# A change to a kernel

A Trainium2 kernel in raw Bass. Each change is traced through the code before it is run; then its result is given, and at the end why.

## The inputs

From the reference program:

~~~python
D_MODEL = 1024
BATCH = 1
SEQ = 256
DEPTH = 2
CONV_CH = D_MODEL // 2
CONV_WIDTH = 31
DIFF_QK_DIM = 64
DIFF_V_DIM = 2 * DIFF_QK_DIM
DIFF_HEADS = D_MODEL // 256
MOBA_HEAD_DIM = 64
MOBA_HEADS = D_MODEL // 128
MOBA_BLOCK = 256
MOBA_TOPK = 3
MOBA_Q_CHUNK = 32
ATTN_Q_BLOCK = 128
D_FF = 4 * D_MODEL
ROPE_THETA = 10000.0
N_BRANCHES = 3
LN_EPS = 1e-5
NEG = -1e30
DEEPNORM_ALPHA = (2.0 * DEPTH) ** 0.25
DEEPNORM_BETA = (8.0 * DEPTH) ** -0.25
COLS_CONV = 2 * CONV_CH
COLS_DIFF_QK = 2 * DIFF_HEADS * DIFF_QK_DIM
COLS_DIFF_V = DIFF_HEADS * DIFF_V_DIM
COLS_MOBA = MOBA_HEADS * MOBA_HEAD_DIM
COLS_GATE = N_BRANCHES * D_MODEL
IN_COLS = COLS_CONV + 2 * COLS_DIFF_QK + COLS_DIFF_V + 3 * COLS_MOBA + COLS_GATE
DEPTH_2 = 1
N_HEADS = 8
HEAD_DIM = 64
ATTN_WIDTH = N_HEADS * HEAD_DIM
KV_RANK = 128
IDX_HEADS = 8
IDX_DIM = 64
TOPK_MAX = 256
Q_BLOCK = 128
CHUNK = 128
GMLP_GROUPS = 4
GMLP_GROUP_DIM = 128
GMLP_WIDTH = GMLP_GROUPS * GMLP_GROUP_DIM
NUM_BUCKETS = 32
def setup_inputs(seed=0):
    out = dict(first_inputs(seed))
    for name, value in second_inputs(seed + 1).items():
        if name != "x":
            out[name + "_2"] = value
    return out
def setup_inputs(seed=0):
    import zlib
    import numpy as np
    out = dict(_drawn_inputs(seed))
    spreads = {}
    factors = {'b_gate': 5.037,
     'conv_b': 4.14,
     'conv_ln_g': 10.295,
     'conv_ln_b': 4.185,
     'lam_q1': 5.681,
     'lam_k1': 2.8,
     'lam_q2': 3.899,
     'lam_k2': 5.542,
     'diff_subln_g': 4.717,
     'b_ff1': 3.237,
     'kv_norm_g_2': 64.0,
     'ln_v_g_2': 162.52,
     'ln_v_b_2': 63.808,
     'b_spatial_2': 143.972,
     'norm1_g_2': 3.248,
     'norm2_g_2': 16.386,
     'router_group_b_2': 20.917,
     'router_expert_b_2': 50.815,
     'final_norm_g_2': 200.0,
     'rel_bias_2': 5.256}
    for name, (base, spread) in spreads.items():
        noise = np.random.default_rng([zlib.crc32(name.encode()), seed]).standard_normal(out[name].shape)
        drawn = base * np.exp(spread * noise) if base else spread * noise
        out[name] = __import__('jax').numpy.asarray(drawn.astype(out[name].dtype))
    for name, factor in factors.items():
        out[name] = (out[name] * factor).astype(out[name].dtype)
    return out
~~~

## The kernel

This version passes the check below. Parts that the changes do not touch are left out, as marked.

~~~python
import math
from contextlib import ExitStack
import numpy as np
import concourse.bass as bass
from concourse import mybir
F32, F32R, I32 = mybir.dt.float32, mybir.dt.float32r, mybir.dt.int32
ALU, ACT, AX = mybir.AluOpType, mybir.ActivationFunctionType, mybir.AxisListType
P = 128
T = 256
TT = T // P
D = 1024
KC = D // P
BANK = 512
NEG = -1e30
LAYERS = 2
CONV_CH, CONV_W = 512, 31
CC = CONV_CH // P
PAD = CONV_W - 1
D_FF = 4 * D
FFJ = D_FF // 256
ALPHA = (2.0 * LAYERS) ** 0.25
LN_EPS = 1e-5
HD = 64
# ... lines 24 to 31 left out
U_FF = U_WO + 4
UNITS = U_FF + 2 * FFJ
RAW, SPLIT = 4, 2
# ... lines 35 to 37 left out
C_CB, C_CG, C_CBT, C_GB, C_F1 = 0, 4, 8, 12, 36
C_CW = 68
C_ALL = C_CW + CONV_W * CC
def unit_cols(u):
    return 12 * P if U_BR <= u < U_WO else UCOLS
N_HEADS, KV_RANK, TOPK, EPS = 8, 128, 64, 1e-6
# ... lines 44 to 58 left out
def raw_inc(u):
    return 48 if U_BR <= u % UNITS < U_WO else 16
# ... lines 61 to 68 stand in the diff
    shape[axis] = n
    return a.broadcast_to(shape)
def build(nc, t, out):
    ctx = ExitStack()
    with ctx:
        def sb(name, shape, dt=F32):
            return ctx.enter_context(nc.sbuf_tensor(name, shape, dt))
        def sem(name):
            return ctx.enter_context(nc.semaphore(name))
        raw = sb("raw", [P, RAW, UCOLS])
# ... lines 79 to 88 left out
        x_nat = sb("x_nat", [P, TT, D])
        lnb = sb("lnb", [P, 3, D])
        gT = sb("gT", [P, 24, T])
        cv = sb("cv", [P, CC, T])
        hpad = sb("hpad", [P, CC, PAD + T])
        rope = sb("rope", [P, 3, 512])
        E = sb("E", [P, 2, 2, T])
# ... lines 96 to 102 left out
        ident = sb("ident", [P, P])
        ones = sb("ones", [P, P])
        mask = sb("mask", [P, P])
        rot = sb("rot", [P, 4, TT, HD])
        prm_all = sb("prm_all", [P, LAYERS, C_ALL])
        prm = sb("prm", [P, C_ALL])
        gsub = sb("gsub", [P, LAYERS, P])
        linit = sb("linit", [P, 2, LAYERS])
        lamv = sb("lamv", [P, 4, LAYERS * HD])
        lams = sb("lams", [P, 2, LAYERS])
        nlam = sb("nlam", [P, LAYERS])
        row_cw = E[0:CONV_W * CC].rearrange("p s i t -> p (s i t)")[:, 0:LAYERS * P].rearrange("p (l c) -> p l c", l=LAYERS)
        row_v = pT[0:C_CW, 0:LAYERS * P].rearrange("p (l c) -> p l c", l=LAYERS)
        nm = sb("nm", [P, 2, 2])
        rs = sb("rs", [P, 2, 2])
        rr = sb("rr", [P, 4, 2])
        ss = sb("ss", [P, TT * 4])
# ... lines 120 to 122 left out
        ln_sq = sb("ln_sq", [P, TT])
        nmr = sb("nmr", [P, TT])
        nw = sb("nw", [P, 3, 8])
        junk = lamv[:, 0, :]
        ps = ctx.enter_context(nc.psum_tensor("ps", [P, 8, BANK], F32))
        ACC, PT_B, O_B, TB, UB = 0, 2, 3, 4, 5
# ... lines 129 to 166 left out
        rot_f = rot[:].rearrange("p k a d -> p (k a d)")
        slot_ids, slot_id, w_slot, most = rot_f[:, 0:CAP], rot_f[:, CAP:CAP + 1], rot_f[:, CAP + 2:CAP + 4], rot_f[:, CAP + 4:CAP + 5]
        later = pT[:, 0:P]
# ... lines 170 to 176 stand in the diff
        bsT = sb("bsT", [P, 4])
        rb = sb("rb", [P, 36])
        wdesc = sb("wdesc", [P, 8])
        rtT = lnb[0:36, 1, 0:T]
        rt = prm_all[:].rearrange("p l (r c) -> p (l r c)", r=3).rearrange("p (r a c) -> p r a c", r=6, a=TT)
        lg = prm[:, 0:TT * 36].rearrange("p (a c) -> p a c", a=TT)
# ... lines 183 to 188 stand in the diff
        sq_sum, normed, ev2, bank_d = [sem(x) for x in ("sq_sum", "normed", "ev2", "bank_d")]
        lateT_done, lateT_c, ws_masked = [sem(x) for x in ("lateT_done", "lateT_c", "ws_masked")]
        UK_T, WS_T, KV_T = 1, 2, 3
        kv_normed, ql_done, ql_c = [sem(x) for x in ("kv_normed", "ql_done", "ql_c")]
        ix_done, ix_rel, ix_sum, sel_ready, bm_ready = [sem(x) for x in ("ix_done", "ix_rel", "ix_sum", "sel_ready", "bm_ready")]
        gel_poly, gel_th, gel_out, lnv_stat, lnv_hat, lnv_out = [sem(x) for x in (
            "gel_poly", "gel_th", "gel_out", "lnv_stat", "lnv_hat", "lnv_out")]
        sp_done, sp_out, ybT_done, yb_hi, yb_lo = [sem(x) for x in ("sp_done", "sp_out", "ybT_done", "yb_hi", "yb_lo")]
        s2_done, s2_max, s2_exp, s2_prob, t2_done, t2_c, v2_done, v2_c, a2_done, a2_hi, a2_lo = [sem(x) for x in (
            "s2_done", "s2_max", "s2_exp", "s2_prob", "t2_done", "t2_c", "v2_done", "v2_c", "a2_done", "a2_hi", "a2_lo")]
        proj_b, proj_a, pm_hi, pm_lo = [sem(x) for x in ("proj_b", "proj_a", "pm_hi", "pm_lo")]
# ... lines 200 to 203 left out
        rows_in = [sem(f"rows_in{q}") for q in range(2)]
        slots_in, pos_ready, more_ready, h2_hid, h2_lod = [sem(x) for x in (
            "slots_in", "pos_ready", "more_ready", "h2_hid", "h2_lod")]
        duo_in = [sem(f"duo_in{s}") for s in range(RING)]
        duo_used, picked, gathered, gath_c, put_ready = [sem(x) for x in (
            "duo_used", "picked", "gathered", "gath_c", "put_ready")]
        th_done, g_out, he_ready, heT_done, heT_c, y_done = [sem(x) for x in (
            "th_done", "g_out", "he_ready", "heT_done", "heT_c", "y_done")]
        y_hid, y_lod, scattered = [[sem(f"{x}{h}") for h in range(2)] for x in ("y_hid", "y_lod", "scattered")]
        summed, shifted = sem("summed"), sem("shifted")
        dve_link2 = sem("dve_link2")
# ... lines 215 to 221 stand in the diff
        tile_done, ln_mean, ln_var, x_out = sem("tile_done"), sem("ln_mean"), sem("ln_var"), sem("x_out")
        rotated, roped, qk_T, qk_copied = sem("rotated"), sem("roped"), sem("qk_T"), sem("qk_copied")
        prm_cur, conv_link = sem("prm_cur"), sem("conv_link")
        csum_done, c_dev, c_sq, c_norm, c_tanh, c_silu, c_hi, c_lo = [sem(x) for x in (
            "csum_done", "c_dev", "c_sq", "c_norm", "c_tanh", "c_silu", "c_hi", "c_lo")]
        score_done, neg_max, exp_done, prob_done, inv_done = sem("score_done"), sem("neg_max"), sem("exp_done"), sem("prob_done"), sem("inv_done")
        probT_done, probT_copied, pv_done, pv_copied, moba_lo = [sem(x) for x in (
            "probT_done", "probT_copied", "pv_done", "pv_copied", "moba_lo")]
        o_normed, oT_done, oT_hid, oT_lod = sem("o_normed"), sem("oT_done"), sem("oT_hid"), sem("oT_lod")
        mixed, m_hi, m_lo = sem("mixed"), sem("m_hi"), sem("m_lo")
        ff_sq, ff_hi, ff_lo = sem("ff_sq"), sem("ff_hi"), sem("ff_lo")
        dve_link, act_link = sem("dve_link"), sem("act_link")
# ... lines 234 to 304 left out
        def latent_act(act, kind, s):
# ... lines 306 to 313 left out
            elif kind == "values":
# ... lines 315 to 317 left out
                nc.scalar.activation(o_lat, ps[:, O_B, 0:256].rearrange("p (i q) -> p i q", i=2), ACT.Copy).then_inc(v2_c, 1)
            else:
                act.wait_ge(a2_done, s + 1)
                nc.scalar.activation(br_hi[:, 0, p, a * P:(a + 1) * P], ps[:, TB, 0:P], ACT.Copy).then_inc(a2_hi, 1)
        def latent_dve(dve, kind, s):
            a, p = s // 4, s % 4
            if kind == "output":
                dve.wait_ge(a2_hi, s + 1)
# ... lines 326 to 344 stand in the diff
                    u = U_BR + c
                    sp.wait_ge(split_done, base + u + 1)
                    for b in range(3):
                        sp.dma_start(unit3(raw, u % RAW, 12, P)[:, b * CC:(b + 1) * CC, :],
                                     w_br[b][:, bass.ds(l * CC, CC), c * P:(c + 1) * P]).then_inc(raw_in[u % RAW], 16)
                for k in range(4):
                    load(base, U_WO + k, unit3(raw, (U_WO + k) % RAW, 2, D), w_o[:, bass.ds(l * KC + 2 * k, 2), :])
                def ff1(u, j):
                    load(base, u, unit3(raw, u % RAW, KC, 256), w_f1[:, bass.ds(l * KC, KC), bass.ds(j * 256, 256)])
# ... lines 354 to 410 left out
            def moe_loads(r):
                def step(p, i=None):
                    if p >= 2 or r is not None:
                        sp.wait_ge(put_ready, moe_counts(r, i)(p - 1, PAIRS, 2))
                    for e in range(2):
                        src = rows_dram[2 * p + e:2 * p + e + 1] if i is None else rows_dram[bass.ds(i * 4 + (2 * p + e), 1)]
# ... lines 417 to 424 left out
            sp.wait_ge(more_ready, 1)
            with sp.If(sp.value_load(more[0:1, 0:1]) > 0):
                with sp.Fori(0, ROUNDS - 1) as r:
                    moe_loads(r)
            for a in range(TT):
                sp.wait_ge(normed, 2 * TT + a + 1)
                sp.dma_start(out.rearrange("o (a p) d -> p (o a) d", p=P)[:, a, :], x_nat[:, a, :]).then_inc(stored, 16)
            sp.wait_ge(stored, 16 * TT)
        @block.gpsimd
# ... lines 434 to 445 stand in the diff
                pool.dma_start(dst, t[name].rearrange("o d -> (o d)").partition_broadcast(P)).then_inc(late2_in, 16)
            pool.dma_start(rb[:, 0:4], t["router_group_b_2"].rearrange("o d -> (o d)").partition_broadcast(P)).then_inc(late2_in, 16)
# ... lines 448 to 450 left out
            pool.wait_ge(xT_done, LAYERS * 8 + 4)
# ... lines 452 to 457 left out
            def bias_load(s):
# ... lines 459 to 461 left out
                src = bass.AP(z_dram, 2 * p * P * 512 + 255 - a * P, [[511, P], [P * 512, 2], [1, P * (a + 1)]])
                pool.dma_start(bias_t[:, s % 2, :, 0:P * (a + 1)], src).then_inc(bias_in[s % 2], 16)
            bias_load(0)
            for s in range(8):
# ... lines 466 to 471 left out
                nc.gpsimd.tensor_tensor(b, b, bc(selm[:, s // 4, 0:nk], 1, 2), ALU.add).then_inc(bm_ready, 1)
            pool.wait_ge(ql_done, 4)
            pool.dma_start(lnb[:, 0, :], t["final_norm_g_2"].partition_broadcast(P)).then_inc(late_in, 16)
# ... lines 475 to 477 left out
                pool.dma_start(slot_id[i * CAP:(i + 1) * CAP], t["c_slots"].rearrange("(s o) -> s o", o=1)).then_inc(slots_in, 16)
# ... lines 479 to 520 stand in the diff
                def split_hi(u):
                    arrived(u)
                    hi(base, u, unit_cols(u))
                def make_xT(k):
                    for b in range(4):
                        act.wait_ge(xT_done, l * 8 + k * 4 + b + 1)
                        nc.scalar.activation(xT_hi[:, 2 * b:2 * b + 2, :], ps[:, ACC + b, :].rearrange("p (c t) -> p c t", c=2), ACT.Copy).then_inc(xT_hid, 1)
                def squares(k):
                    for a in range(TT):
# ... lines 530 to 537 stand in the diff
                    two = bank.rearrange("p (c t) -> p c t", c=2)
                    sc = u - 10
                    if 0 <= sc < TASKS:
# ... lines 541 to 544 left out
                        for i in range(2):
                            last = nc.scalar.activation(E[:, sc % 2, i, 0:nk], score[:, i, 0:nk], ACT.Exp,
                                                        bias=nm[:, sc % 2, i:i + 1], accum_out=rs[:, sc % 2, i:i + 1])
# ... lines 548 to 550 left out
                    if u in (0, 2):
                        nc.scalar.activation(cv[:, u:u + 2, :], two, ACT.Copy, scale=0.5).then_inc(evac_a, 1)
                    elif u in (1, 3):
                        nc.scalar.activation(hpad[:, u - 1:u + 1, PAD:], two, ACT.Tanh, scale=0.5).then_inc(evac_a, 1)
# ... lines 555 to 557 left out
                    elif u >= U_GATE:
                        for c in range(2):
# ... lines 560 to 565 stand in the diff
                        nk = P * (sn % 2 + 1)
                        for i in range(2):
                            last = nc.scalar.activation(E[:, sn % 2, i, 0:nk], E[:, sn % 2, i, 0:nk], ACT.Copy, scale=rr[:, sn % 4, i:i + 1])
                        last.then_inc(prob_done, 1)
                    if u - 2 in U_QK:
                        n = U_QK.index(u - 2)
                        act.wait_ge(qk_T, l * 8 + n + 1)
                        nc.scalar.activation(qkT[:, n // 2, 2 * (n % 2):2 * (n % 2) + 2, :], ps[:, TB, :].rearrange("p (c t) -> p c t", c=2), ACT.Copy).then_inc(qk_copied, 1)
# ... lines 574 to 584 left out
                    for sv in (u - 13,) + ((TASKS - 1,) if u == U_BR - 1 else ()):
# ... lines 586 to 589 left out
                        if sv < 8:
                            nc.scalar.activation(o_nat[:, a, h, :], value, ACT.Copy, scale=rr[:, sv % 4, 0:1])
                            nc.scalar.activation(junk, value, ACT.Square, scale=rr[:, sv % 4, 0:1], accum_out=ss[:, a * 4 + h:a * 4 + h + 1]).then_inc(pv_copied, 1)
# ... lines 593 to 597 left out
                    if u == 22:
                        act.wait_ge(c_dev, l + 1)
                        nc.scalar.activation(hpad[:, :, PAD:], cv[:], ACT.Square).then_inc(c_sq, 1)
                    if u == 25:
# ... lines 602 to 608 stand in the diff
                        act.wait_ge(oT_done, l * 4 + h + 1)
                        nc.scalar.activation(br_hi[:, 1, h, :], ps[:, TB, 0:T], ACT.Copy).then_inc(oT_hid, 1)
                    if u == 27:
                        act.wait_ge(c_silu, l + 1)
                        nc.scalar.activation(br_hi[:, 0], cv[:], ACT.Copy).then_inc(c_hi, 1)
                for c in range(KC):
                    split_hi(U_BR + c + 2)
                    act.wait_ge(mixed, l * KC + c + 1)
                    nc.scalar.activation(xT_hi[:, c, :], mix[:, c % 2, 0, :], ACT.Copy, scale=0.5).then_inc(m_hi, 1)
# ... lines 618 to 638 left out
                with act.Fori(0, FFJ // 2 - 1) as i:
                    for q in range(2):
# ... lines 641 to 643 left out
                        for v in (u + 2, u + 3):
                            act.wait_ge(raw_in[v % RAW], l * RAW_INCS[v % RAW] + i * 16 + raw_count(v))
                            hi(base, v, UCOLS, i * 4)
                            if v == u + 2:
# ... lines 648 to 654 stand in the diff
                else:
                    act.wait_ge(raw_in[u % RAW], i * 48 + split_counts(u))
                hi(0, u, n, None if i is None else i * 12)
            def square_sums(src, k, count):
                for a in range(TT):
                    act.wait_ge(x_out, LAYERS * 8 + X_CREDIT + count[a])
                    last = nc.scalar.activation(hn[:, a, :], src[:, a, :], ACT.Square, accum_out=ss[:, a:a + 1])
                last.then_inc(sq_sum, 1)
            def make_xT2(k):
                for b in range(4):
                    act.wait_ge(xT_done, LAYERS * 8 + k * 4 + b + 1)
# ... lines 666 to 795 left out
            square_sums(x_nat, 2, (3, 3))
# ... lines 797 to 837 stand in the diff
                    return sum(n for v, n in CONV_TAPS.items() if v < u)
                def make_xT(k):
                    for b in range(4):
                        dve.wait_ge(xT_hid, l * 8 + k * 4 + b + 1)
                        nc.vector.tensor_tensor(xT_lo[:, 2 * b:2 * b + 2, :], ps[:, ACC + b, :].rearrange("p (c t) -> p c t", c=2),
                                                xT_hi[:, 2 * b:2 * b + 2, :].bitcast(F32), ALU.subtract).then_inc(xT_lod, 1)
                def layer_norm(k, u):
                    def add_half(a, h):
                        cols = slice(h * BANK, (h + 1) * BANK)
                        if (a, h) == (TT - 1, 1):
                            dve.wait_ge(unit_done, base + u + 1 + SPLIT_CREDIT)
                        else:
                            dve.wait_ge(tile_done, l * 6 + k * 3 + 2 * a + h + 1)
# ... lines 851 to 857 stand in the diff
                            else:
                                dve.wait_ge(lnb2_in, l * 32 + 32)
                        nc.vector.tensor_scalar(mv[:, a, 0:1], ln_sum[:, a, 0:1], ln_sum[:, a, 1:2], -1.0 / D, ALU.add, ALU.mult).then_inc(ln_mean, 1)
# ... lines 861 to 883 stand in the diff
                    if 0 <= s < TASKS:
                        nk = P * (s % 2 + 1)
                        e = E[:, s % 2, :, 0:nk]
# ... lines 887 to 901 stand in the diff
                        x = ps[:, UB + u % 3, :].rearrange("p (a h d) -> p a h d", a=TT, d=HD)
# ... lines 903 to 910 left out
                        nc.vector.tensor_tensor(r1, x, bc(rot[:, q], 2, 4), ALU.mult)
# ... lines 912 to 915 left out
                    for n in range(conv_taps(u), conv_taps(u + 1)):
                        k, c = conv[n]
                        w = prm[:, C_CW + k * CC + c:C_CW + k * CC + c + 1]
                        if k == 0:
                            nc.vector.tensor_scalar(cv[:, c, :], hpad[:, c, 0:T], w, prm[:, C_CB + c:C_CB + c + 1], ALU.mult, ALU.add).then_inc(conv_link, 1)
                        else:
                            dve.wait_ge(conv_link, l * len(conv) + n - 1)
                            nc.vector.scalar_tensor_tensor(out=cv[:, c, :], in0=hpad[:, c, k:k + T], scalar=w, in1=cv[:, c, :], op0=ALU.mult, op1=ALU.add).then_inc(conv_link, 1)
                    if u == 21:
                        dve.wait_ge(csum_done, l * 2 + 1)
# ... lines 926 to 945 stand in the diff
                        nc.vector.scalar_tensor_tensor(out=cv[:], in0=hpad[:, :, PAD:], scalar=1.0, in1=cv[:], op0=ALU.add, op1=ALU.mult).then_inc(c_silu, 1)
                    for s in (u - 14,) + ((TASKS - 2, TASKS - 1) if u == U_BR - 1 else ()):
                        if 8 <= s < TASKS:
                            a, h = s % 2, (s % 8) // 2
                            dve.wait_ge(pv_copied, l * TASKS + s + 1)
                            nc.vector.tensor_tensor(br_lo[:, 2, h, a * P:(a + 1) * P], moba_o[:, s % 2, :],
                                                    br_hi[:, 2, h, a * P:(a + 1) * P].bitcast(F32), ALU.subtract).then_inc(moba_lo, 1)
                    if 24 <= u < 28:
                        h = u - 24
                        dve.wait_ge(oT_hid, l * 4 + h + 1)
                        nc.vector.tensor_tensor(br_lo[:, 1, h, :], ps[:, TB, 0:T], br_hi[:, 1, h, :].bitcast(F32), ALU.subtract).then_inc(oT_lod, 1)
# ... lines 957 to 962 left out
                for c in range(KC):
# ... lines 964 to 971 left out
                        last = nc.vector.scalar_tensor_tensor(out=m[:, b, :], in0=gT[:, b * KC + c, :], scalar=1.0, in1=ys[b], op0=ALU.add, op1=ALU.mult)
# ... lines 973 to 979 stand in the diff
                mixed_lo(KC - 1)
# ... lines 981 to 984 left out
                make_xT(1)
# ... lines 986 to 1011 left out
                    ff_turn(i)
# ... lines 1013 to 1019 stand in the diff
                ins.then_inc(dve_link2, 1)
                dve.wait_ge(dve_link2, n2[0])
            def rsqrt2(v, y, z):
                then(nc.vector.tensor_scalar(y.bitcast(I32), v.bitcast(I32), -0.5, float(0x5F3759DF), ALU.mult, ALU.add))
# ... lines 1024 to 1056 left out
            def top_keys(a, part):
                nk = P * (a + 1)
                x, work, tmp, m8 = idx[:, a, 0:nk], cv[:, 2, 0:nk], cv[:, 3, 0:nk], nw[:, 0, :]
                diag = x[:, nk - P:nk]
# ... lines 1061 to 1119 left out
            for w in range(W_PB):
# ... lines 1121 to 1131 left out
                if W_V <= w < W_GA:
# ... lines 1133 to 1136 left out
                    dst = (vg, ug)[n // 2][:, :, 256 * (n % 2):256 * (n % 2) + 256]
# ... lines 1138 to 1309 left out
        def _(pe):
# ... lines 1311 to 1335 left out
            def rows_unit(u, left, start, stop, ready=None):
                w = weights(u, 2, D)
                for a in range(TT):
                    for h in range(2):
                        for k in range(2):
                            last = mm3(ps[:, ACC + 2 * a + h, :], [x[:, k, a * P:(a + 1) * P] for x in left],
                                       [x[:, k, h * BANK:(h + 1) * BANK] for x in w], start and k == 0, stop and k == 1)
                        if stop and (a, h) != (TT - 1, 1):
# ... lines 1344 to 1358 stand in the diff
                base = l * UNITS
                def ready(u):
                    pe.wait_ge(split_done, base + u + 1 + RAW_CREDIT)
                def make_xT(k):
                    for half in range(2):
                        pe.wait_ge(x_out, l * 8 + 4 * k + 2 * half + 1)
                        for c in range(4 * half, 4 * half + 4):
                            for a in range(TT):
                                last = nc.tensor.transpose(ps[:, ACC + c // 2, (c % 2) * T + a * P:(c % 2) * T + (a + 1) * P], x_nat[:, a, c * P:(c + 1) * P], ident[:])
                            if c % 2 == 1:
                                last.then_inc(xT_done, 1)
                def scores(s):
# ... lines 1371 to 1373 left out
                    kind, c, a = 2 * (s // 8), (s % 8) // 2, s % 2
# ... lines 1375 to 1387 left out
                def values(s):
# ... lines 1389 to 1394 left out
                    for i in range(1 if s < 8 else 2):
                        for b in range(a + 1):
                            p = pT[:, (2 * i + b) * P:(2 * i + b + 1) * P]
                            if s < 8:
                                last = nc.tensor.matmul(o, p, vv[:, 0, b, h * P:(h + 1) * P], start=b == 0, stop=b == a)
# ... lines 1400 to 1406 stand in the diff
                        v = u - 3
                        if v in U_QK:
# ... lines 1409 to 1416 left out
                        scores(u - 10)
                    if 0 <= u - 12 < TASKS:
# ... lines 1419 to 1424 stand in the diff
                        if n >= 1:
                            pe.wait_ge(qk_copied, l * 8 + n)
                        for c in range(2):
                            for a in range(TT):
                                last = nc.tensor.transpose(ps[:, TB, c * T + a * P:c * T + (a + 1) * P], rope[:, n % 2, a * 256 + c * P:a * 256 + (c + 1) * P], ident[:])
                        last.then_inc(qk_T, 1)
                    if u == 21:
                        pe.wait_ge(conv_link, (l + 1) * CONV_W * CC)
# ... lines 1433 to 1703 left out
def constants():
# ... lines 1705 to 1709 left out
    scale = np.float32(HD ** -0.5)
# ... lines 1711 to 1715 left out
    t5 = (np.arange(32)[:, None] == bucket[None, :]) & (n >= 0)[None, :]
# ... lines 1717 to 1734 left out
~~~

## The check

Each version is built for the chip and then run in the instruction-level simulator with its race detector on. The run must end, and the outputs must be finite and agree with the reference within bounds. A version can fail by a data race, a semaphore race, a deadlock, NaN or inf, wrong values, a read of memory that it has not written, or a refusal by the build. The simulator fills memory that was never written with NaN and refuses most reads of bytes that still belong to an earlier tile.

## Change 1, to the kernel above

~~~diff
--- before.py
+++ after.py
@@ -61,8 +61,7 @@
 def raw_count(u):
     return sum(raw_inc(v) for v in range(u % RAW, u + 1, RAW))
 RAW_INCS = [raw_count(UNITS - RAW + s) for s in range(RAW)]
-CONSTS, BCASTS = 11 * 16, 6 * 16
-ACT_LINKS, DVE_LINKS = 1, 93
+PARAMS, CONSTS, BCASTS = 6 * 16, 4 * 16, 6 * 16
 def bc(ap, axis, n):
     a = ap.unsqueeze(axis)
     shape = list(a.shape)
@@ -170,7 +169,7 @@
         placed = pT[:].rearrange("p (q t) -> p q t", q=2)
         more = sb("more", [1, 1], I32)
         t5 = o_nat[0:32].rearrange("p s h d -> p (s h d)")[:, 0:512]
-        relb = cv[0:32, 0, 0:N_HEADS]
+        relb = lnb[0:32, 2, 512:512 + N_HEADS]
         t5_row = lnb[0:N_HEADS, 2, 0:512]
         nm2, rs2 = sb("nm2", [P, 4, 2]), sb("rs2", [P, 4, 2])
         wi = sb("wi", [P, TT, 8])
@@ -183,6 +182,7 @@
         comb = prm[:, TT * 36:TT * 68].rearrange("p (a c) -> p a c", a=TT)
         member, pos = rt[:, 5], rt[:, 4]
         rowsT = lamv[0:32].rearrange("p a d -> p (a d)").rearrange("p (k t) -> p k t", k=2)
+        z_row = nc.dram_tensor("z_row", (N_HEADS, 512), F32, kind="Internal").ap()
         z_dram = nc.dram_tensor("z_dram", (N_HEADS, P, 512), F32, kind="Internal")
         rows_dram = nc.dram_tensor("rows_dram", (N_EXPERTS, 2, T), F32, kind="Internal").ap()
         z_stored, late_in, late2_in, late3_in = [sem(x) for x in ("z_stored", "late_in", "late2_in", "late3_in")]
@@ -215,7 +215,8 @@
         raw_in = [sem(f"raw_in{s}") for s in range(RAW)]
         hi_done, split_done, unit_done = sem("hi_done"), sem("split_done"), sem("unit_done")
         evac_a, evac_d = sem("evac_a"), sem("evac_d")
-        const_in, bcast_in, x_in, lnb1_in, lnb2_in = sem("const_in"), sem("bcast_in"), sem("x_in"), sem("lnb1_in"), sem("lnb2_in")
+        ident_in, prm_in, z_row_in = sem("ident_in"), sem("prm_in"), sem("z_row_in")
+        const_in, bcast_in, x_in, lnb1_in, lnb2_in = sem("const_in"), sem("bcast_in"), [sem(f"x_in{a}") for a in range(TT)], sem("lnb1_in"), sem("lnb2_in")
         setup_p, setup_mm, setup_c, lam_sum, lam_exp = sem("setup_p"), sem("setup_mm"), sem("setup_c"), sem("lam_sum"), sem("lam_exp")
         PRM_ROWS, T5_ROW = 1, 2
         xT_done, xT_hid, xT_lod = sem("xT_done"), sem("xT_hid"), sem("xT_lod")
@@ -326,19 +327,28 @@
                 nc.vector.tensor_tensor(br_lo[:, 0, p, a * P:(a + 1) * P], ps[:, TB, 0:P], br_hi[:, 0, p, a * P:(a + 1) * P].bitcast(F32), ALU.subtract).then_inc(a2_lo, 1)
         @block.sync
         def _(sp):
-            sp.dma_start(x_nat[:], t["x"].rearrange("o (a p) d -> p (o a) d", p=P)).then_inc(x_in, 16)
+            for a in range(TT):
+                sp.dma_start(x_nat[:, a, :], t["x"].rearrange("o (a p) d -> p (o a) d", p=P)[:, a, :]).then_inc(x_in[a], 16)
             def load(base, u, dst, src):
                 sp.wait_ge(split_done, base + u + 1)
                 sp.dma_start(dst, src).then_inc(raw_in[u % RAW], 16)
             for l in range(LAYERS):
                 base = l * UNITS
                 for u in range(U_BR):
-                    if u == 2:
-                        sp.wait_ge(const_in, CONSTS)
+                    if (l, u) == (0, RAW):
+                        for dst, src in ((row_cw, t["conv_w"].rearrange("l k o (c p) -> (k o c) l p", p=P)),
+                                         (row_v[C_CB:C_CG], t["conv_b"].rearrange("l (c p) -> c l p", p=P)),
+                                         (row_v[C_CG:C_CBT], t["conv_ln_g"].rearrange("l (c p) -> c l p", p=P)),
+                                         (row_v[C_CBT:C_GB], t["conv_ln_b"].rearrange("l (c p) -> c l p", p=P)),
+                                         (row_v[C_GB:C_F1], t["b_gate"].rearrange("l (c p) -> c l p", p=P)),
+                                         (row_v[C_F1:C_CW], t["b_ff1"].rearrange("l (c p) -> c l p", p=P))):
+                            sp.dma_start(dst, src).then_inc(prm_in, 16)
+                        for dst, src in ((rot[:], t["c_rot"].rearrange("k (a p) d -> p k a d", p=P)), (mask[:], t["c_mask"]), (t5, t["c_t5"]), (relb, t["rel_bias_2"])):
+                            sp.dma_start(dst, src).then_inc(const_in, 16)
                     load(base, u, unit3(raw, u % RAW, KC, 256), w_in[:, bass.ds(l * KC, KC), COLS_OF[u] * 256:(COLS_OF[u] + 1) * 256])
                     if u == 12:
                         sp.wait_ge(x_out, l * 8 + X_CREDIT)
-                        sp.wait_ge(z_stored, 16)
+                        sp.wait_ge(z_row_in, 16)
                         for i, name in enumerate(("ln1_g", "ln1_b", "b_ff2")):
                             sp.dma_start(lnb[:, i, :], t[name][bass.ds(l, 1), :].rearrange("o d -> (o d)").partition_broadcast(P)).then_inc(lnb1_in, 16)
                 for c in range(KC):
@@ -434,12 +444,15 @@
         def _(pool):
             nc.gpsimd.memset(hpad[:, :, 0:PAD], 0.0).then_inc(setup_p, 1)
             nc.gpsimd.memset(ones[:], 1.0).then_inc(setup_p, 1)
+            pool.wait_ge(raw_in[1], 16)
             for i, name in enumerate(("lam_q1", "lam_k1", "lam_q2", "lam_k2")):
                 pool.dma_start(lamv[:, i, :], t[name].rearrange("l d -> (l d)").partition_broadcast(P)).then_inc(bcast_in, 16)
             pool.dma_start(gsub[:].rearrange("p l d -> p (l d)"), t["diff_subln_g"].rearrange("l d -> (l d)").partition_broadcast(P)).then_inc(bcast_in, 16)
             pool.dma_start(linit[:].rearrange("p l d -> p (l d)"), t["c_lam"].rearrange("l d -> (l d)").partition_broadcast(P)).then_inc(bcast_in, 16)
             for i in range(8):
                 nc.gpsimd.memset(wdesc[:, i:i + 1], float(8 - i))
+            pool.wait_ge(z_row_in, 16)
+            pool.dma_start(z_dram.ap(), bc(z_row, 1, P)).then_inc(z_stored, 16)
             pool.wait_ge(x_out, LAYERS * 8 + X_CREDIT)
             pool.dma_start(lnb[:, 0, :], t["norm1_g_2"].rearrange("o d -> (o d)").partition_broadcast(P)).then_inc(late_in, 16)
             for dst, name in ((lnb[:, 1, :], "norm2_g_2"), (lnv_g, "ln_v_g_2"), (lnv_b, "ln_v_b_2"), (kvg, "kv_norm_g_2")):
@@ -479,42 +492,19 @@
         @block.scalar
         def _(act):
             links = [0]
-            def link(ins, base=0):
+            def link(ins):
                 links[0] += 1
                 ins.then_inc(act_link, 1)
-                act.wait_ge(act_link, base + links[0])
-            for dst, src in ((ident[:], t["c_ident"]), (mask[:], t["c_mask"]),
-                             (rot[:], t["c_rot"].rearrange("k (a p) d -> p k a d", p=P)),
-                             (row_cw, t["conv_w"].rearrange("l k o (c p) -> (k o c) l p", p=P)),
-                             (row_v[C_CB:C_CG], t["conv_b"].rearrange("l (c p) -> c l p", p=P)),
-                             (row_v[C_CG:C_CBT], t["conv_ln_g"].rearrange("l (c p) -> c l p", p=P)),
-                             (row_v[C_CBT:C_GB], t["conv_ln_b"].rearrange("l (c p) -> c l p", p=P)),
-                             (row_v[C_GB:C_F1], t["b_gate"].rearrange("l (c p) -> c l p", p=P)),
-                             (row_v[C_F1:C_CW], t["b_ff1"].rearrange("l (c p) -> c l p", p=P)),
-                             (t5, t["c_t5"]), (relb, t["rel_bias_2"])):
-                act.dma_start(dst, src).then_inc(const_in, 16)
+                act.wait_ge(act_link, links[0])
+            act.dma_start(ident[:], t["c_ident"]).then_inc(ident_in, 16)
             def hi(base, u, n=UCOLS, i=None):
                 turn = (base + u) if i is None else (base + i + u)
                 act.wait_ge(unit_done, turn + 1)
                 nc.scalar.activation(w_hi[:, u % SPLIT, 0:n], raw[:, u % RAW, 0:n], ACT.Copy).then_inc(hi_done, 1)
-            for u in range(2):
-                act.wait_ge(raw_in[u], 16)
-                hi(0, u)
-            act.wait_ge(setup_mm, PRM_ROWS)
-            rows_v = ps[:, 7, :].rearrange("p (l c) -> p l c", l=LAYERS)
-            for a, b, scale in ((C_CB, C_CG, 1.0), (C_CG, C_F1, 0.5), (C_F1, C_ALL, 1.0)):
-                last = nc.scalar.activation(prm_all[:, :, a:b], rows_v[:, :, a:b], ACT.Copy, scale=scale)
-            last.then_inc(setup_c, 1)
-            act.wait_ge(setup_c, PRM_ROWS)
-            act.wait_ge(setup_mm, T5_ROW)
-            nc.scalar.activation(t5_row, ps[0:N_HEADS, 6, :], ACT.Copy).then_inc(setup_c, 1)
-            act.wait_ge(setup_c, T5_ROW)
-            act.dma_start(z_dram.ap(), bc(t5_row, 1, P)).then_inc(z_stored, 16)
-            act.wait_ge(lam_sum, 1)
-            nc.scalar.activation(lams[:], lams[:], ACT.Exp).then_inc(lam_exp, 1)
+            act.wait_ge(raw_in[0], 16)
+            hi(0, 0)
             for l in range(LAYERS):
-                links[0] = 0
-                base, lbase = l * UNITS, l * ACT_LINKS
+                base = l * UNITS
                 ev = [0]
                 def arrived(u, n=16):
                     act.wait_ge(raw_in[u % RAW], l * RAW_INCS[u % RAW] + raw_count(u))
@@ -530,8 +520,12 @@
                         act.wait_ge(ln_mean, l * 2 * TT + k * TT + a + 1)
                         nc.scalar.activation(ln_junk[:, a, :], x_nat[:, a, :], ACT.Square, bias=mv[:, a, 0:1], accum_out=ln_sq[:, a:a + 1]).then_inc(ln_var, 1)
                 make_xT(0)
-                nc.scalar.activation(prm[:], prm_all[:, bass.ds(l, 1), :].rearrange("p o c -> p (o c)"), ACT.Copy).then_inc(prm_cur, 1)
-                act.wait_ge(prm_cur, l + 1)
+                if l == 0:
+                    act.wait_ge(raw_in[1], 16)
+                    hi(0, 1)
+                else:
+                    nc.scalar.activation(prm[:], prm_all[:, l, :], ACT.Copy).then_inc(prm_cur, 1)
+                    act.wait_ge(prm_cur, l + 1)
                 for u in range(U_BR):
                     split_hi(u + 2)
                     bank = ps[:, UB + u % 3, :]
@@ -560,6 +554,23 @@
                             g = 2 * (u - U_GATE) + c
                             last = nc.scalar.activation(gT[:, g, :], two[:, c, :], ACT.Tanh, scale=0.5, bias=prm[:, C_GB + g:C_GB + g + 1])
                         last.then_inc(evac_a, 1)
+                    if (l, u) == (0, 1):
+                        act.wait_ge(setup_mm, PRM_ROWS)
+                        rows_v = ps[:, TB, :].rearrange("p (l c) -> p l c", l=LAYERS)
+                        for a, b, scale in ((C_CB, C_CG, 1.0), (C_CG, C_F1, 0.5), (C_F1, C_ALL, 1.0)):
+                            last = nc.scalar.activation(prm_all[:, :, a:b], rows_v[:, :, a:b], ACT.Copy, scale=scale)
+                        last.then_inc(setup_c, 1)
+                        act.wait_ge(setup_c, PRM_ROWS)
+                        nc.scalar.activation(prm[:], prm_all[:, l, :], ACT.Copy).then_inc(prm_cur, 1)
+                        act.wait_ge(prm_cur, l + 1)
+                    if (l, u) == (0, 2):
+                        act.wait_ge(setup_mm, T5_ROW)
+                        nc.scalar.activation(t5_row, ps[0:N_HEADS, O_B, :], ACT.Copy).then_inc(setup_c, 1)
+                        act.wait_ge(setup_c, T5_ROW)
+                        act.dma_start(z_row, t5_row).then_inc(z_row_in, 16)
+                    if (l, u) == (0, 5):
+                        act.wait_ge(lam_sum, 1)
+                        nc.scalar.activation(lams[:], lams[:], ACT.Exp).then_inc(lam_exp, 1)
                     sn = u - 11
                     if 8 <= sn < TASKS:
                         act.wait_ge(inv_done, l * 8 + sn - 7)
@@ -602,7 +613,7 @@
                         act.wait_ge(c_norm, l + 1)
                         for c in range(CC):
                             last = nc.scalar.activation(cv[:, c, :], cv[:, c, :], ACT.Identity, scale=prm[:, C_CG + c:C_CG + c + 1], bias=prm[:, C_CBT + c:C_CBT + c + 1])
-                        link(last, lbase)
+                        link(last)
                         nc.scalar.activation(hpad[:, :, PAD:], cv[:], ACT.Tanh).then_inc(c_tanh, 1)
                     if 24 <= u < 28:
                         h = u - 24
@@ -648,7 +659,6 @@
                                 square_hi(j, q)
                 squares(1)
                 split_hi(UNITS + 1)
-            assert links[0] == ACT_LINKS
             def hi2(u, n=UCOLS, i=None):
                 if i is None:
                     act.wait_ge(raw_in[u % RAW], split_counts(u))
@@ -797,41 +807,28 @@
         @block.vector
         def _(dve):
             links = [0]
-            def link(ins, base=0):
+            def link(ins):
                 links[0] += 1
                 ins.then_inc(dve_link, 1)
-                dve.wait_ge(dve_link, base + links[0])
-            def rsqrt_seed(v, y, base):
-                link(nc.vector.tensor_scalar(y.bitcast(I32), v.bitcast(I32), -0.5, float(0x5F3759DF), ALU.mult, ALU.add), base)
-            def rsqrt_step(v, y, z, base):
-                link(nc.vector.tensor_tensor(z, y, y, ALU.mult), base)
-                link(nc.vector.scalar_tensor_tensor(out=z, in0=z, scalar=-0.5, in1=v, op0=ALU.mult, op1=ALU.mult), base)
-                link(nc.vector.scalar_tensor_tensor(out=y, in0=z, scalar=1.5, in1=y, op0=ALU.add, op1=ALU.mult), base)
-            def rsqrt(v, y, z, base):
-                rsqrt_seed(v, y, base)
+                dve.wait_ge(dve_link, links[0])
+            def rsqrt_seed(v, y):
+                link(nc.vector.tensor_scalar(y.bitcast(I32), v.bitcast(I32), -0.5, float(0x5F3759DF), ALU.mult, ALU.add))
+            def rsqrt_step(v, y, z):
+                link(nc.vector.tensor_tensor(z, y, y, ALU.mult))
+                link(nc.vector.scalar_tensor_tensor(out=z, in0=z, scalar=-0.5, in1=v, op0=ALU.mult, op1=ALU.mult))
+                link(nc.vector.scalar_tensor_tensor(out=y, in0=z, scalar=1.5, in1=y, op0=ALU.add, op1=ALU.mult))
+            def rsqrt(v, y, z):
+                rsqrt_seed(v, y)
                 for _ in range(3):
-                    rsqrt_step(v, y, z, base)
+                    rsqrt_step(v, y, z)
             def split(base, u, n=UCOLS, i=None):
                 turn = (base + u) if i is None else (base + i + u)
                 dve.wait_ge(hi_done, turn + 1)
                 nc.vector.tensor_tensor(w_lo[:, u % SPLIT, 0:n], raw[:, u % RAW, 0:n], w_hi[:, u % SPLIT, 0:n].bitcast(F32), ALU.subtract).then_inc(split_done, 1)
             dve.sem_inc(split_done, RAW_CREDIT)
             split(0, 0)
-            dve.wait_ge(setup_p, 2)
-            dve.wait_ge(const_in, CONSTS)
-            dve.wait_ge(bcast_in, BCASTS)
-            pairs = lamv[:].rearrange("p (a b) d -> p b a d", b=2)
-            link(nc.vector.tensor_tensor(pairs[:, 0], pairs[:, 0], pairs[:, 1], ALU.mult))
-            nc.vector.tensor_reduce(lams[:], pairs[:, 0].rearrange("p a (l d) -> p a l d", l=LAYERS), AX.X, ALU.add).then_inc(lam_sum, 1)
-            for i in range(LAYERS):
-                nc.vector.tensor_scalar(gsub[:, i, :], gsub[:, i, :], linit[:, 1, i:i + 1], None, ALU.mult)
-            dve.wait_ge(lam_exp, 1)
-            link(nc.vector.tensor_tensor(nlam[:], lams[:, 1, :], lams[:, 0, :], ALU.subtract))
-            link(nc.vector.tensor_tensor(nlam[:], nlam[:], linit[:, 0, :], ALU.subtract))
-            first_links = links[0]
             for l in range(LAYERS):
-                links[0] = first_links
-                base, lbase = l * UNITS, l * DVE_LINKS
+                base = l * UNITS
                 conv = [(k, 2 * pair + c) for pair in range(2) for k in range(CONV_W) for c in range(2)]
                 assert sum(CONV_TAPS.values()) == len(conv)
                 def conv_taps(u):
@@ -851,7 +848,7 @@
                         return nc.vector.scalar_tensor_tensor(out=x_nat[:, a, cols], in0=x_nat[:, a, cols], scalar=1.0 if k else ALPHA, in1=ps[:, ACC + 2 * a + h, :], op0=ALU.mult, op1=ALU.add, accum_out=ln_sum[:, a, h:h + 1])
                     for a in range(TT):
                         add_half(a, 0)
-                        link(add_half(a, 1), lbase)
+                        link(add_half(a, 1))
                         if a == 0:
                             if k == 0:
                                 dve.wait_ge(lnb1_in, l * 48 + 48)
@@ -861,23 +858,38 @@
                         dve.wait_ge(ln_mean, l * 2 * TT + k * TT + a + 1)
                         last = nc.vector.scalar_tensor_tensor(out=ln_y[:, a, :], in0=x_nat[:, a, :], scalar=mv[:, a, 0:1], in1=lnb[:, 0, :], op0=ALU.add, op1=ALU.mult)
                     dve.wait_ge(ln_var, l * 2 * TT + k * TT + TT)
-                    link(last, lbase)
-                    link(nc.vector.tensor_scalar(nw[:, 0, 0:TT], ln_sq[:], 1.0 / D, LN_EPS, ALU.mult, ALU.add), lbase)
-                    rsqrt(nw[:, 0, 0:TT], nw[:, 1, 0:TT], nw[:, 2, 0:TT], lbase)
+                    link(last)
+                    link(nc.vector.tensor_scalar(nw[:, 0, 0:TT], ln_sq[:], 1.0 / D, LN_EPS, ALU.mult, ALU.add))
+                    rsqrt(nw[:, 0, 0:TT], nw[:, 1, 0:TT], nw[:, 2, 0:TT])
                     for h in range(2):
                         cols = slice(h * BANK, (h + 1) * BANK)
                         for a in range(TT):
                             nc.vector.scalar_tensor_tensor(out=x_nat[:, a, cols], in0=ln_y[:, a, cols], scalar=nw[:, 1, a:a + 1], in1=lnb[:, 1, cols], op0=ALU.mult, op1=ALU.add).then_inc(x_out, 1)
                 make_xT(0)
                 split(base, 1)
-                dve.wait_ge(prm_cur, l + 1)
                 for u in range(U_BR):
+                    if u == 2:
+                        dve.wait_ge(prm_cur, l + 1)
+                    if (l, u) == (0, 1):
+                        dve.wait_ge(setup_p, 2)
+                    if (l, u) == (0, 4):
+                        dve.wait_ge(const_in, CONSTS)
+                        dve.wait_ge(bcast_in, BCASTS)
+                        pairs = lamv[:].rearrange("p (a b) d -> p b a d", b=2)
+                        link(nc.vector.tensor_tensor(pairs[:, 0], pairs[:, 0], pairs[:, 1], ALU.mult))
+                        nc.vector.tensor_reduce(lams[:], pairs[:, 0].rearrange("p a (l d) -> p a l d", l=LAYERS), AX.X, ALU.add).then_inc(lam_sum, 1)
+                        for i in range(LAYERS):
+                            nc.vector.tensor_scalar(gsub[:, i, :], gsub[:, i, :], linit[:, 1, i:i + 1], None, ALU.mult)
+                    if (l, u) == (0, 7):
+                        dve.wait_ge(lam_exp, 1)
+                        link(nc.vector.tensor_tensor(nlam[:], lams[:, 1, :], lams[:, 0, :], ALU.subtract))
+                        link(nc.vector.tensor_tensor(nlam[:], nlam[:], linit[:, 0, :], ALU.subtract))
                     s = u - 10
                     if 0 <= s < TASKS:
                         dve.wait_ge(score_done, l * TASKS + s + 1)
                         nk = P * (s % 2 + 1)
                         diag = score[:, :, nk - P:nk]
-                        link(nc.vector.tensor_tensor(diag, diag, bc(mask[:], 1, 2), ALU.add), lbase)
+                        link(nc.vector.tensor_tensor(diag, diag, bc(mask[:], 1, 2), ALU.add))
                         nc.vector.tensor_reduce(nm[:, s % 2, :], score[:, :, 0:nk], AX.X, ALU.max, negate=True).then_inc(neg_max, 1)
                     split(base, u + 2, unit_cols(u + 2))
                     s = u - 11
@@ -887,15 +899,15 @@
                         r = rr[:, s % 4, :]
                         dve.wait_ge(exp_done, l * TASKS + s + 1)
                         if s < 8:
-                            link(nc.vector.reciprocal(r, rs[:, s % 2, :]), lbase)
-                            link(nc.vector.scalar_tensor_tensor(out=r[:, 1:2], in0=r[:, 1:2], scalar=rs[:, s % 2, 0:1], in1=nlam[:, bass.ds(l, 1)], op0=ALU.mult, op1=ALU.mult), lbase)
+                            link(nc.vector.reciprocal(r, rs[:, s % 2, :]))
+                            link(nc.vector.scalar_tensor_tensor(out=r[:, 1:2], in0=r[:, 1:2], scalar=rs[:, s % 2, 0:1], in1=nlam[:, l:l + 1], op0=ALU.mult, op1=ALU.mult))
                             nc.vector.scalar_tensor_tensor(out=e[:, 0], in0=e[:, 1], scalar=r[:, 1:2], in1=e[:, 0], op0=ALU.mult, op1=ALU.add).then_inc(prob_done, 1)
                         else:
                             nc.vector.reciprocal(r, rs[:, s % 2, :]).then_inc(inv_done, 1)
                     if u in (1, 3):
                         dve.wait_ge(evac_a, l * EV_A + u + 1)
                         cs = slice(u - 1, u + 1)
-                        link(nc.vector.scalar_tensor_tensor(out=hpad[:, cs, PAD:], in0=hpad[:, cs, PAD:], scalar=1.0, in1=cv[:, cs, :], op0=ALU.add, op1=ALU.mult), lbase)
+                        link(nc.vector.scalar_tensor_tensor(out=hpad[:, cs, PAD:], in0=hpad[:, cs, PAD:], scalar=1.0, in1=cv[:, cs, :], op0=ALU.add, op1=ALU.mult))
                     if u in U_QK:
                         n = U_QK.index(u)
                         q = 0 if n // 2 in (0, 2) else 2
@@ -926,20 +938,20 @@
                         nc.vector.scalar_tensor_tensor(out=cv[:], in0=bc(ps[:, TB, T:2 * T], 1, CC), scalar=-1.0 / CONV_CH, in1=cv[:], op0=ALU.mult, op1=ALU.add).then_inc(c_dev, 1)
                     if u == 22:
                         dve.wait_ge(pv_copied, l * TASKS + 8)
-                        link(nc.vector.tensor_scalar(nw[:, 0, :], ss[:], 1.0 / P, LN_EPS, ALU.mult, ALU.add), lbase)
-                        rsqrt(nw[:, 0, :], nw[:, 1, :], nw[:, 2, :], lbase)
+                        link(nc.vector.tensor_scalar(nw[:, 0, :], ss[:], 1.0 / P, LN_EPS, ALU.mult, ALU.add))
+                        rsqrt(nw[:, 0, :], nw[:, 1, :], nw[:, 2, :])
                         heads = o_nat[:].rearrange("p a h d -> p (a h) d")
-                        link(nc.vector.tensor_tensor(heads, heads, bc(nw[:, 1, :], 2, P), ALU.mult), lbase)
+                        link(nc.vector.tensor_tensor(heads, heads, bc(nw[:, 1, :], 2, P), ALU.mult))
                     if u == 23:
                         dve.wait_ge(csum_done, l * 2 + 2)
                         v, y, z = (rope[:, 0, 0:T], rope[:, 1, 0:T], rope[:, 2, 0:T])
-                        link(nc.vector.tensor_scalar(v, ps[:, TB, T:2 * T], 1.0 / CONV_CH, LN_EPS, ALU.mult, ALU.add), lbase)
-                        nc.vector.tensor_tensor(heads, heads, bc(gsub[:, bass.ds(l, 1), :].rearrange("p o d -> p (o d)"), 1, 8), ALU.mult).then_inc(o_normed, 1)
-                        rsqrt_seed(v, y, lbase)
-                        rsqrt_step(v, y, z, lbase)
+                        link(nc.vector.tensor_scalar(v, ps[:, TB, T:2 * T], 1.0 / CONV_CH, LN_EPS, ALU.mult, ALU.add))
+                        nc.vector.tensor_tensor(heads, heads, bc(gsub[:, l, :], 1, 8), ALU.mult).then_inc(o_normed, 1)
+                        rsqrt_seed(v, y)
+                        rsqrt_step(v, y, z)
                     if u == 24:
-                        rsqrt_step(v, y, z, lbase)
-                        rsqrt_step(v, y, z, lbase)
+                        rsqrt_step(v, y, z)
+                        rsqrt_step(v, y, z)
                         nc.vector.tensor_tensor(cv[:], cv[:], bc(y, 1, CC), ALU.mult).then_inc(c_norm, 1)
                     if u == 26:
                         dve.wait_ge(c_tanh, l + 1)
@@ -973,7 +985,7 @@
                     last.then_inc(evac_d, 1)
                     split(base, u + 2, unit_cols(u + 2))
                     dve.wait_ge(evac_d, l * KC + c + 1)
-                    link(nc.vector.tensor_tensor(m[:, 0, :], m[:, 0, :], m[:, 1, :], ALU.add), lbase)
+                    link(nc.vector.tensor_tensor(m[:, 0, :], m[:, 0, :], m[:, 1, :], ALU.add))
                     nc.vector.tensor_tensor(m[:, 0, :], m[:, 0, :], m[:, 2, :], ALU.add).then_inc(mixed, 1)
                     if c >= 1:
                         mixed_lo(c - 1)
@@ -1013,7 +1025,6 @@
                 ff_turn(FFJ // 2 - 2, last=True)
                 layer_norm(1, UNITS - 1)
                 split(base, UNITS)
-            assert links[0] == first_links + DVE_LINKS, links[0] - first_links
             n2 = [0]
             def then(ins):
                 n2[0] += 1
@@ -1344,15 +1355,7 @@
                             last.then_inc(tile_done, 1)
                 last.then_inc(unit_done, 1)
             pe.sem_inc(unit_done, SPLIT_CREDIT)
-            pe.wait_ge(const_in, CONSTS)
-            for i in range(LAYERS):
-                nc.tensor.transpose(ps[:, 7, i * 256:i * 256 + C_CW], row_v[:, i, :], ident[0:C_CW, 0:C_CW])
-                last = nc.tensor.transpose(ps[:, 7, i * 256 + C_CW:i * 256 + C_ALL], row_cw[:, i, :], ident[0:CONV_W * CC, 0:CONV_W * CC])
-            last.then_inc(setup_mm, 1)
-            nc.tensor.matmul(ps[0:N_HEADS, 6, :], relb, t5, start=True, stop=True).then_inc(setup_mm, 1)
-            pe.wait_ge(setup_p, 2)
-            pe.wait_ge(x_in, 16)
-            pe.wait_ge(setup_c, PRM_ROWS)
+            pe.wait_ge(ident_in, 16)
             pe.sem_inc(x_out, X_CREDIT)
             xT = (xT_hi, xT_lo)
             for l in range(LAYERS):
@@ -1400,7 +1403,15 @@
                             else:
                                 last = nc.tensor.matmul(o[i * HD:(i + 1) * HD], vv[:, 1, b, (2 * h + i) * HD:(2 * h + i + 1) * HD], p, start=b == 0, stop=b == a)
                     last.then_inc(pv_done, 1)
-                make_xT(0)
+                if l == 0:
+                    for a in range(TT):
+                        pe.wait_ge(x_in[a], 16)
+                        for c in range(KC):
+                            last = nc.tensor.transpose(ps[:, ACC + c // 2, (c % 2) * T + a * P:(c % 2) * T + (a + 1) * P], x_nat[:, a, c * P:(c + 1) * P], ident[:])
+                            if a == TT - 1 and c % 2 == 1:
+                                last.then_inc(xT_done, 1)
+                else:
+                    make_xT(0)
                 for u in range(U_BR):
                     ready(u)
                     if u >= 3:
@@ -1419,6 +1430,18 @@
                         prob_transposes(u - 12)
                     if 0 <= u - 13 < TASKS:
                         values(u - 13)
+                    if (l, u) == (0, 1):
+                        pe.wait_ge(prm_in, PARAMS)
+                        for i in range(LAYERS):
+                            nc.tensor.transpose(ps[:, TB, i * 256:i * 256 + C_CW], row_v[:, i, :], ident[0:C_CW, 0:C_CW])
+                            last = nc.tensor.transpose(ps[:, TB, i * 256 + C_CW:i * 256 + C_ALL], row_cw[:, i, :], ident[0:CONV_W * CC, 0:CONV_W * CC])
+                        last.then_inc(setup_mm, 1)
+                    if (l, u) == (0, 2):
+                        pe.wait_ge(const_in, CONSTS)
+                        nc.tensor.matmul(ps[0:N_HEADS, O_B, :], relb, t5, start=True, stop=True).then_inc(setup_mm, 1)
+                    if (l, u) == (0, 5):
+                        pe.wait_ge(setup_c, T5_ROW)
+                        pe.wait_ge(setup_p, 2)
                     if u - 2 in U_QK:
                         n = U_QK.index(u - 2)
                         pe.wait_ge(roped, l * 8 + n + 1)
~~~

### Trace

1. Hunks in order.
- Constants: `CONSTS` 176 becomes 64, `PARAMS` 96 is new, and the link totals go.
- `relb` moves from `cv` to `lnb[0:32, 2, 512:520]`.
- New DRAM `z_row`. New semaphores `ident_in`, `prm_in`, `z_row_in`, and `x_in` becomes a pair.
- SP: x in two DMAs; ten setup DMAs before load 4; the lnb load waits `z_row_in`.
- Pool: waits `raw_in[1]`, then writes `z_dram` from `z_row`.
- ScalarE: setup moves to u=1, 2 and 5, using banks TB (4) and O_B (3); `prm` copy at u=1 in layer 0.
- VectorE: running link counts; lambda work at u=4 and 7; the `prm_cur` wait moves to u=2.
- TensorE: x transposes per half, parameter transposes at u=1, t5 matmul at u=2, waits at u=5.

2. Do running link counts equal the old ones? Per layer on VectorE: two layer norms of 14 (2 add_half, 1, 1, rsqrt 10) give 28. Mask adds give 16, reciprocal pairs 16, u=1 and 3 give 2, u=22 gives 1+10+1=12, u=23 gives 1+1+3=5, u=24 gives 6, and mixing gives 8. The total is 93, the deleted `DVE_LINKS`, so no unseen line holds a `link(..., lbase)`. The three setup links now fall inside layer 0, and the count still matches the increments. ScalarE has one per layer, shown. No stale `lbase` caller remains.

3. Start-up. SP loads 0 to 3 pass on the split credit; this takes `RAW_CREDIT` as 4, whose line is left out. The ten setup DMAs precede load 4's wait, so they depend on no engine. TensorE posts the `unit_done` credit, then waits `ident_in` 16, a lone ScalarE DMA. ScalarE runs `hi(0, 0)` on `raw_in[0]`, VectorE runs `split(0, 0)`, and TensorE transposes a=0 over all four ACC banks, then a=1, with `xT_done` raised at a=1 for c=1,3,5,7. That makes four increments, and each bank holds both halves by then. `make_xT` on ScalarE wants 1 to 4. Nothing reads a bank earlier.

4. The first units. ScalarE issues `hi(0, 1)` after make_xT; VectorE's `split(base, 1)` follows its make_xT and wants `hi_done` 2. TensorE u=0 wants `split_done` 5, then u=1 wants 6. ScalarE `split_hi(3)` at u=1 wants `unit_done` 4, met by the credit of 2 (value left out) and units 0 and 1, both before TensorE's `prm_in` wait. ScalarE then waits `setup_mm` 1, copies, and raises `prm_cur`. VectorE at u=2 waits for it after finishing split 3. The chain has no back edge.

5. u=2 and u=5. TensorE waits `const_in` 64 = 4 DMAs, multiplies and raises `setup_mm` to 2. ScalarE copies, `setup_c` reaches 2, and the `z_row` DMA goes. VectorE u=4 waits `bcast_in` 96: four lam loads, gsub and linit make 6. ScalarE u=5 waits `lam_sum`, raised at VectorE u=4 before anything that needs ScalarE u=5. VectorE u=7 waits `lam_exp`. TensorE u=5 waits `setup_c` 2 from ScalarE u=2. All resolve.

6. Can bank TB collide? ScalarE reads TB at u=1. The next visible TensorE write there is the qk transpose, which waits `roped`. Roped work starts after VectorE passed `prm_cur`, raised after the TB reads completed through `setup_c`. Unit banks are 5 to 7. Regions in TB are 0:68, 68:192, 256:324 and 324:448, inside 512. Order holds.

7. Bank 3 was filled by the x transposes. Before the u=2 matmul, TensorE passed `ready(1)`, so `split_done` 6 had arrived. That split sits behind VectorE's last xT read, itself behind ScalarE's `xT_hid`. Reads of bank 3 are over. The later reader of bank 3, ScalarE's t5 copy, precedes TensorE's u=5 wait and any values task at u=13.

8. Borrowed SBUF. `row_cw` lies in E, whose next writer is Exp at u=10. `row_v` lies in pT, whose copies start with the transposes from u=12. Both are read under `setup_mm` 1. `t5` is `o_nat`, next written from u=13. `cv` is now written at u=0, and `relb` no longer lies there. `lnb` slot 2: `relb` columns 512:520 and `t5_row` 0:512 are disjoint, and SP's overwrite at u=12 waits `z_row_in` 16, which follows both the matmul and the DMA read. The t5 operands start at partition 0, with the same shapes as before, and the output is 8 by 512 fp32, exactly one bank.

9. Does anyone read `prm` early? ScalarE u=0 and 1 use scale 0.5 with no bias; gates come after. VectorE reads it in the taps. Taps at u=1 would precede the wait; `CONV_TAPS` is left out. `rot` and `mask` are read from U_QK and u=10, behind `const_in` at u=4 provided U_QK starts past the conv units 0 to 3, which the branches for u 0 to 3 support. The pad memset is covered by `setup_p` at u=1, and `ones` by TensorE's wait at u=5.

10. Is `raw_in[1]` >= 16 on Pool ambiguous? The second load on that slot is load 5, which waits `split_done` 6, behind ScalarE's own `raw_in[1]` wait. The first 16 increments are load 1's alone.

11. `lamv` is written by Pool DMAs and read at VectorE u=4. `junk`, the same bytes, is written by ScalarE from u=13, after `lam_sum`. `gsub` is scaled at u=4 and read at u=23, with many waited links between. `nlam` is linked at u=7 and read at u=11.

12. `z_dram`: the old SP wait on `z_stored` ordered the write with everything after u=12, Pool's reads included. It is gone. The write is now a Pool DMA, and the reader is `bias_load` on the same queue. The Trainium skill's DMA page says one queue does not order a dependent DMA; only the completion semaphore does. Is there a Pool wait on `z_stored`? The lines before `src` and those before `def bias_load` are left out, so this cannot be closed on the page. In time the write has two layers to land, but a race detector needs an order, such as that wait. The semaphore keeps its name and increment, which suggests a waiter elsewhere, without proof.

13. Other operands: `bc(z_row, 1, P)` gives (8, 128, 512), matching `z_dram`. `x_nat` halves use the same pattern as the output store. Layer 1 copies `prm` from `prm_all[:, l, :]`, and its VectorE wait at u=2 sees `prm_cur` 2.

14. Weighing. No visible line gives a deadlock, a bank conflict or stale data. The riskiest new access is the t5 matmul into bank 3, closed by `ready(1)` behind VectorE's make_xT. The residual risks are an unwaited `z_stored` (a possible data race) and a tap at u=1. The forecast is that the version passes.

Verdict before the run: it passes the check (chance of passing: 77 in 100).

### Result

The version passed the check. It also gave the right result on a Trainium2 chip.

## Why change 1 passed

A near version failed with a semaphore race:

~~~text
SemaphoreRace: PE (I-5311) waits for semaphore $202 x_in >= 16, which can be met by SP (I-52) (incremented it to 16) and also by SP (I-53) (incremented it to 32): on hardware the wait may pass after either.
~~~

From that version to this one:

~~~diff
--- before.py
+++ after.py
@@ -217,5 +217,5 @@
         evac_a, evac_d = sem("evac_a"), sem("evac_d")
         ident_in, prm_in, z_row_in = sem("ident_in"), sem("prm_in"), sem("z_row_in")
-        const_in, bcast_in, x_in, lnb1_in, lnb2_in = sem("const_in"), sem("bcast_in"), sem("x_in"), sem("lnb1_in"), sem("lnb2_in")
+        const_in, bcast_in, x_in, lnb1_in, lnb2_in = sem("const_in"), sem("bcast_in"), [sem(f"x_in{a}") for a in range(TT)], sem("lnb1_in"), sem("lnb2_in")
         setup_p, setup_mm, setup_c, lam_sum, lam_exp = sem("setup_p"), sem("setup_mm"), sem("setup_c"), sem("lam_sum"), sem("lam_exp")
         PRM_ROWS, T5_ROW = 1, 2
@@ -329,5 +329,5 @@
         def _(sp):
             for a in range(TT):
-                sp.dma_start(x_nat[:, a, :], t["x"].rearrange("o (a p) d -> p (o a) d", p=P)[:, a, :]).then_inc(x_in, 16)
+                sp.dma_start(x_nat[:, a, :], t["x"].rearrange("o (a p) d -> p (o a) d", p=P)[:, a, :]).then_inc(x_in[a], 16)
             def load(base, u, dst, src):
                 sp.wait_ge(split_done, base + u + 1)
@@ -1406,5 +1406,5 @@
                 if l == 0:
                     for a in range(TT):
-                        pe.wait_ge(x_in, 16 * (a + 1))
+                        pe.wait_ge(x_in[a], 16)
                         for c in range(KC):
                             last = nc.tensor.transpose(ps[:, ACC + c // 2, (c % 2) * T + a * P:(c % 2) * T + (a + 1) * P], x_nat[:, a, c * P:(c + 1) * P], ident[:])
~~~

The easiest place to break it was the split load of `x`. The old kernel issued one DMA for all of `x_nat`, and `pe.wait_ge(x_in, 16)` had one source. The change issues two DMAs back to back with no wait between them, and TensorE transposes half 0 before half 1 need have landed.

The near version kept one `x_in` and waited `16 * (a + 1)`. The message says that the wait for 16 by I-5311 can be met by I-52 or by I-53. The Trainium skill's DMA page gives the reason: a DMA's engines finish independently, and two DMAs in flight that share a semaphore can fill each other's count. TensorE could then read half 0 while part of it is stale.

`[sem(f"x_in{a}") for a in range(TT)]`, `.then_inc(x_in[a], 16)` and `pe.wait_ge(x_in[a], 16)` give each half its own count, so 16 means that this half is complete. The shared `prm_in` and `const_in` are safe for another reason: `PARAMS` is 6 * 16 = 96 for six DMAs and `CONSTS` is 4 * 16 = 64 for four, and the printed waits ask for the full totals.

The trace in hindsight. The forecast was right. The deciding place was only touched: step 1 notes that "`x_in` becomes a pair", and step 3 follows the transposes without testing the `x_in[a]` waits, so the main risk was never closed. The recount holds: VectorE links are 28+16+16+2+12+5+6+8 = 93. Steps 3, 4, 9 and 12 leaned on left-out lines (the credits, `CONV_TAPS`, `U_QK`, any Pool wait on `z_stored`). The pass shows that the checker found no race on `z_dram` and no early tap that fails; which unseen line orders `z_dram` stays unprinted.

To carry over. When one DMA is split so that a consumer can start on the first part, check that each partial wait has a semaphore of its own, unless the increments that it does not count are ordered after the wait or after the increments that it counts; without such an order, a shared semaphore is sound there only for a wait on the full total.
